# A change to a kernel

A Trainium2 kernel in Tile. Each change is traced through the code before it is run; then its result is given, and at the end why.

## The inputs

From the reference program:

~~~python
D_MODEL = 1024
BATCH = 1
SEQ = 2048
DEPTH = 1
D_PLE = 256
GRID_W = 64
D_SSM = 512
SSM_GROUP = 16
N_SSM_GROUPS = D_SSM // SSM_GROUP
SSM_STATE = 64
DT_MIN = 1e-3
DT_MAX = 1e-1
D_NA = 512
NA_HEADS = 8
NA_HEAD_DIM = D_NA // NA_HEADS
NA_ROWS_MAX = 8
NA_COLS = 16
D_MIX = D_SSM + D_NA
D_IN_PROJ = 2 * D_SSM + 4 * D_NA
EPS = 1e-6
kernel_name = "hybrid_s5_natten_sandwich_ple_encoder"
_drawn_inputs = setup_inputs
def setup_inputs(seed: int = 0) -> dict:
    key = jax.random.key(seed)
    ks = jax.random.split(key, 24)
    f32 = jnp.float32
    G, P, H = N_SSM_GROUPS, SSM_STATE, SSM_GROUP
    nrm = lambda kk, shape, s: jax.random.normal(kk, shape, f32) * s
    n_idx = jnp.arange(P, dtype=f32)
    return {
        "x": nrm(ks[0], (BATCH, SEQ, D_MODEL), 1.0),
        "p": nrm(ks[1], (DEPTH, BATCH, SEQ, D_PLE), 1.0),
        "norm_pre": 1.0 + nrm(ks[2], (DEPTH, D_MODEL), 0.02),
        "norm_post": 1.0 + nrm(ks[3], (DEPTH, D_MODEL), 0.02),
        "w_in": nrm(ks[4], (DEPTH, D_MODEL, D_IN_PROJ), D_MODEL ** -0.5),
        "ssm_a_re": -0.5 + nrm(ks[5], (DEPTH, 2, G, P), 0.01),
        "ssm_a_im": math.pi * n_idx + nrm(ks[6], (DEPTH, 2, G, P), 0.01),
        "ssm_log_dt": jax.random.uniform(ks[7], (DEPTH, 2, G), f32,
                                         minval=math.log(DT_MIN), maxval=math.log(DT_MAX)),
        "ssm_b_re": nrm(ks[8], (DEPTH, 2, G, P, H), H ** -0.5),
        "ssm_b_im": nrm(ks[9], (DEPTH, 2, G, P, H), H ** -0.5),
        "ssm_c_re": nrm(ks[10], (DEPTH, 2, G, H, P), P ** -0.5),
        "ssm_c_im": nrm(ks[11], (DEPTH, 2, G, H, P), P ** -0.5),
        "ssm_d": nrm(ks[12], (DEPTH, G, H), 1.0),
        "w_glu": nrm(ks[13], (DEPTH, D_SSM, D_SSM), D_SSM ** -0.5),
        "b_glu": nrm(ks[14], (DEPTH, D_SSM), 0.01),
        "na_rpb": nrm(ks[15], (DEPTH, NA_HEADS, 2 * NA_ROWS_MAX - 1, 2 * NA_COLS - 1), 0.02),
        "w_out": nrm(ks[16], (DEPTH, D_MIX, D_MODEL), D_MIX ** -0.5),
        "w_ple": nrm(ks[17], (DEPTH, D_PLE, D_MODEL), D_PLE ** -0.5),
        "ple_norm": 1.0 + nrm(ks[18], (DEPTH, D_MODEL), 0.02),
        "w_ple_gate": nrm(ks[19], (DEPTH, D_MODEL, D_MODEL), D_MODEL ** -0.5),
    }
def setup_inputs(seed=0):
    import zlib
    import numpy as np
    out = dict(_drawn_inputs(seed))
    spreads = {}
    factors = {'norm_post': 15.007,
     'ssm_a_re': 200.0,
     'b_glu': 8.0,
     'na_rpb': 8.0,
     'ple_norm': 110.069,
     'ssm_b_re': 2.847,
     'ssm_b_im': 2.842,
     'ssm_c_re': 2.823,
     'ssm_c_im': 2.821}
    for name, (base, spread) in spreads.items():
        noise = np.random.default_rng([zlib.crc32(name.encode()), seed]).standard_normal(out[name].shape)
        drawn = base * np.exp(spread * noise) if base else spread * noise
        out[name] = __import__('jax').numpy.asarray(drawn.astype(out[name].dtype))
    for name, factor in factors.items():
        out[name] = (out[name] * factor).astype(out[name].dtype)
    return out
~~~

## The kernel

This version passes the check below. Parts that the changes do not touch are left out, as marked.

~~~python
import itertools
import math
from contextlib import ExitStack
import numpy as np
import concourse.bass as bass
import concourse.tile as tile
from concourse import mybir
F32 = mybir.dt.float32
F32R = mybir.dt.float32r
I32 = mybir.dt.int32
AF = mybir.ActivationFunctionType
ALU = mybir.AluOpType
PSUM = bass.MemoryType.PSUM
DRAM = bass.MemoryType.DRAM
S = 2048
DM = 1024
KT = DM // 128
G = 32
H = 16
T = 8
FAC = T + 1
NTAB = T + 2
NCH = S // T
NPR = NCH // 2
FINE, COARSE = 16, NPR // 16
NROT = FINE + COARSE + 1
GB = 2
NB = G // GB
GD = 2 * GB
EPS = 1e-6
RATE = (8.9, 12.1)
STEPS = 64
# ... lines 33 to 37 left out
def ap_of(t, offset, dims):
    return bass.AP(t.tensor, t.offset + offset, dims)
class Layer:
    def __init__(self, ctx, tc, a):
        self.ctx, self.tc, self.nc, self.a = ctx, tc, tc.nc, a
    def rsqrt_small(self, pool, v, shape, tag):
# ... lines 44 to 48 left out
        nc.vector.tensor_scalar(r.bitcast(I32), i, -1, 0x5F3759DF, ALU.mult, ALU.add)
        for _ in range(3):
            nc.vector.tensor_mul(t, r, r)
            nc.vector.scalar_tensor_tensor(t, t, -0.5, v, ALU.mult, ALU.mult)
            nc.vector.scalar_tensor_tensor(r, t, 1.5, r, ALU.add, ALU.mult)
        return r
    def slot(self, tag, n, shape=(128, 4096), dt=F32):
        return self.xp.tile(list(shape), dt, tag=tag, name=n, bufs={"A": 5, "B": 2, "C": 1}[tag])
    class Ring:
        def __init__(self, slot, off, shape, n):
            self.size = math.prod(shape)
            self.views = [self.shaped(slot[:, off + i * self.size : off + (i + 1) * self.size], shape) for i in range(n)]
# ... lines 61 to 69 left out
            self.at = (self.at + 1) % len(self.views)
            return self.views[self.at]
    def setup(self):
        nc, tc, a, ctx = self.nc, self.tc, self.a, self.ctx
        self.const = ctx.enter_context(tc.tile_pool(name="const", bufs=1))
        self.dram = ctx.enter_context(tc.tile_pool(name="dram", bufs=1, space=DRAM))
        c = self.const
        self.ps = ctx.enter_context(tc.tile_pool(name="ps", bufs=1, space=PSUM))
# ... lines 78 to 83 stand in the diff
        self.u_scr = [d.tile([128, T, NCH], F32, name=f"u_scr{m}") for m in range(4)]
        self.y_scr = [d.tile([4, 128, T, 64], F32, name=f"y_scr{b}") for b in range(4)]
        self.q_scr = [d.tile([128, S], F32, name=f"q_scr{m}") for m in range(4)]
        self.kk_scr = [d.tile([128, S], F32, name=f"kk_scr{m}") for m in range(4)]
        self.v_scr = [d.tile([4, 4, 128, 128], F32, name=f"v_scr{m}") for m in range(4)]
        self.zn_scr = [d.tile([128, 4, 512], F32, name=f"zn_scr{b}") for b in range(4)]
        self.zs_scr = [d.tile([128, 4, 512], F32, name=f"zs_scr{b}") for b in range(4)]
        self.k_scr = [d.tile([H, GB, 240], F32, name=f"k_scr{n}") for n in range(NB)]
        self.tab_scr = d.tile([128, NB, NTAB, 2, GD], F32, name="tab_scr")
        self.rot_scr = d.tile([128, NB, 2, GD, NROT], F32, name="rot_scr")
        self.ys_scr = [d.tile([128, 4, 512], F32, name=f"ys_scr{b}") for b in range(4)]
        self.yn_scr = [d.tile([128, 4, 512], F32, name=f"yn_scr{b}") for b in range(4)]
# ... lines 96 to 101 stand in the diff
        self.xh.append(self.slot(th, f"xh{b}", (128, KT, 512), F32R))
        self.xl.append(self.slot(tl, f"xl{b}", (128, KT, 512), F32R))
        xl, xh = self.xl[b], self.xh[b]
        xt = a["xT"].rearrange("(k p) t -> p k t", p=128)
        for k in range(KT):
            xr = self.xs.tile([128, 512], F32, tag="xr", name="xr", bufs=4)
            nc.sync.dma_start(xr, xt[:, k, 512 * b : 512 * b + 512])
            g = self.gpre[:, k : k + 1]
            nc.scalar.activation(xh[:, k, :], xr, AF.Copy, scale=g)
            nc.vector.scalar_tensor_tensor(xl[:, k, :], xr, g, xh.bitcast(F32)[:, k, :], ALU.mult, ALU.subtract)
            if k % 2:
                yield
    def row_sums(self, b):
        nc = self.nc
        ss = self.xs.tile([128, 4, 2], F32, tag="ss", name="ss", bufs=2)
        for i, e in itertools.product(range(4), range(2)):
# ... lines 118 to 123 left out
        nc.vector.tensor_scalar(var, var, 1.0 / DM, EPS, ALU.mult, ALU.add)
        return self.rsqrt_small(self.xs, var, [128, 4], "rx")
    def row_scale(self, b, r):
# ... lines 127 to 132 left out
        nc.scalar.copy(self.rbc[:, 512 * b : 512 * b + 512], pb)
    def w_tiles(self, pool):
        return [pool.tile([128, KT, 128], F32R, tag=t, name=t) for t in ("wh", "wl")]
    def load_half(self, w, col, half, mul=1.0):
        nc = self.nc
        wh, wl = w
        sl = slice(4 * half, 4 * half + 4)
        wr = self.rp.tile([128, 4, 128], F32, tag="raw", name="wr", bufs=2)
        nc.sync.dma_start(wr, self.a["w_in"].rearrange("(k p) c -> p k c", p=128)[:, sl, col : col + 128])
        nc.scalar.mul(wh[:, sl], wr, mul)
        nc.vector.scalar_tensor_tensor(wl[:, sl], wr, mul, wh.bitcast(F32)[:, sl], ALU.mult, ALU.subtract)
    def load_w(self, col, pool=None, mul=1.0):
        w = self.w_tiles(pool or self.wp)
# ... lines 146 to 148 left out
    def dense(self, *args, **kw):
        return self.run_steps(self.dense_steps(*args, **kw))
    @staticmethod
    def run_steps(steps):
        while True:
            try:
                next(steps)
            except StopIteration as e:
                return e.value
    def dense_steps(self, w, b, banks=4, tag=None):
        nc = self.nc
        wh, wl = w
        ps = self.bank(banks) if tag is None else self.tagged(tag)
        n = 0
        for k in range(KT):
            for st, mv in ((wh, self.xh[b]), (wh, self.xl[b]), (wl, self.xh[b])):
                nc.tensor.matmul(ps, st[:, k, :], mv[:, k, :], start=n == 0, stop=n == 3 * KT - 1)
                n += 1
                yield
        return ps
    def bank(self, n=3):
        self.nbank = (self.nbank + 1) % n
        return self.tagged(("pm", "pm", "pm", "pv")[self.nbank])
    def tagged(self, t):
        return self.ps.tile([128, 512], F32, tag=t, name="pd", bufs={"pm": 3, "pv": 1}.get(t, 2))
    def ps2(self, tag):
        return self.ps.tile([128, 512], F32, tag=tag, name="p_" + tag, bufs=2)
    def project(self, col, evac, out=None):
        w = self.load_w(col, mul=0.125 if 1024 <= col < 1536 else 1.0)
        for b in range(4):
            ps = self.dense(w, b)
            if b == 0 and out is not None:
                with self.tc.issue_after(self.last_pe()):
                    self.ssm_out(*out)
            evac(b, ps, self.rbc[:, 512 * b : 512 * b + 512])
    def start(self):
        nc, a = self.nc, self.a
        w = [self.w_tiles(self.xs if m == 2 else self.wp) for m in range(3)]
        x = self.load_x(0)
        for half in range(2):
            for m in range(3):
# ... lines 190 to 192 left out
                if m != 1:
                    next(x, None)
# ... lines 195 to 201 left out
        for b in range(4):
            if b < 3:
                self.run_steps(self.load_x(b + 1))
            r = self.row_sums(b)
            ps = []
            for m in range(3):
                ps.append(self.dense(w[m], b, tag=("pv", "qk", "qk")[m] if b % 2 else "pm"))
# ... lines 209 to 212 left out
    def ev_u(self, m):
        def f(b, ps, rb):
            nc = self.nc
            t = self.ev.tile([128, T, 64], F32, tag="ev", name="ev_u")
            nc.vector.tensor_mul(
                t[:, ::-1, :], ps.rearrange("p (c t) -> p t c", t=T), rb.rearrange("p (c t) -> p t c", t=T)
            )
            nc.sync.dma_start(self.u_scr[m][:, :, 64 * b : 64 * b + 64], t)
        return f
    def ev_z(self, scr, m, mul):
        def f(b, ps, rb):
            nc = self.nc
            t = self.ev.tile([128, 512], F32, tag="ev", name="ev_z")
            nc.vector.scalar_tensor_tensor(t, ps, mul, rb, ALU.mult, ALU.mult)
# ... lines 227 to 233 stand in the diff
            nc = self.nc
            t = self.ev.tile([128, 512], F32, tag="ev", name="ev_q")
            v = lambda z: z.rearrange("p (r j c) -> p j r c", j=4, c=16)
            nc.vector.tensor_mul(t.rearrange("p (j r c) -> p j r c", j=4, c=16), v(ps), v(rb))
            nc.sync.dma_start(self.q_scr[m][:, 512 * b : 512 * b + 512], t)
        return f
    def rotated(self, t, ps, rb):
# ... lines 241 to 244 left out
    def rot_rows(self, b):
        for lo in (0, 4):
            row = (8 * b + lo - 4) % 32
            yield slice(64 * lo, 64 * lo + 256), slice(64 * row, 64 * row + 256)
    def ev_k(self, m):
        def f(b, ps, rb):
# ... lines 251 to 253 left out
            for s, d in self.rot_rows(b):
                nc.sync.dma_start(self.kk_scr[m][:, d], t[:, s])
        return f
    def ev_v(self, m):
        def f(b, ps, rb):
# ... lines 259 to 261 left out
            w3 = lambda x: ap_of(x, 56, [list(x.ap[0]), [64, 8], [-56, 2], [1, 8]])
# ... lines 263 to 268 left out
            nc.scalar.copy(vt, pt.rearrange("p (i c) -> p i c", i=4))
            v = self.v_scr[m].rearrange("i j p d -> i p j d")
# ... lines 271 to 273 left out
    def ssm_tables(self):
# ... lines 275 to 277 left out
        p, c = self.gt, self.st
# ... lines 279 to 283 left out
        nc.sync.dma_start(ld, ap_of(a["log_dt"], 0, [[0, 128], [1, N]]))
# ... lines 285 to 287 left out
        E.tensor_scalar(nsgn, sgn, -1.0, 1.0, ALU.mult, ALU.mult)
# ... lines 289 to 296 left out
        nc.scalar.activation(rot[:, :, 0, :, NROT - 1], w(t1), AF.Exp, scale=2.0 * T)
        E.tensor_mul(phi, dt, ai)
        E.tensor_scalar(k, phi, 1.0 / TWO_PI, MAGIC, ALU.mult, ALU.add)
        E.tensor_scalar(k, k, MAGIC, 1.0, ALU.subtract, ALU.mult)
# ... lines 301 to 303 left out
        for cc in (c1, c2, c3):
            E.tensor_scalar(t1, k, -cc, 1.0, ALU.mult, ALU.mult)
# ... lines 306 to 310 left out
        V.tensor_scalar(ab, phi, -1.0, None, ALU.mult)
        V.tensor_max(ab, ab, phi)
        nc.scalar.activation(cos, ab, AF.Sin, scale=-1.0, bias=hpi)
# ... lines 314 to 316 left out
        rpt = lambda k0, n, ri: ap_of(tab, (k0 * 2 + ri) * GD, [list(tab.ap[0]), [NTAB * 2 * GD, NB], [0, n], [1, GD]])
# ... lines 318 to 323 left out
        E.tensor_scalar(w(nre), one(1, 0), -1.0, 1.0, ALU.add, ALU.mult)
# ... lines 325 to 336 left out
        E.tensor_scalar(one(FAC, 1), w(t1), sgn, 1.0, ALU.mult, ALU.mult)
        def cmul(src, by, dst, n, ent, rpt):
            if n > 2:
                cmul(src, by, dst, 2, ent, rpt)
                return cmul(src + 2, by, dst + 2, n - 2, ent, rpt)
            t = [p.tile([128, NB, 2, GD], F32, tag=f"cm{i}", name=f"cm{i}")[:, :, 0:n, :] for i in range(4)]
            for o, x, y in zip(t, (0, 1, 0, 1), (0, 1, 1, 0)):
                E.tensor_mul(o, ent(src, n, x), rpt(by, n, y))
# ... lines 345 to 348 left out
        E.tensor_scalar(ent(0, T + 1, 1), ent(0, T + 1, 1), sgn, 1.0, ALU.mult, ALU.mult)
        nc.sync.dma_start(self.tab_scr, tab)
        rent = lambda k0, n, ri: rot[:, :, ri, :, k0 : k0 + n].rearrange("p n g k -> p n k g")
        rrpt = lambda k0, n, ri: ap_of(rot, ri * GD * NROT + k0,
# ... lines 353 to 357 left out
        for ri, x in enumerate((cos, sin)):
            E.tensor_scalar(rot[:, :, ri, :, 1], w(x), 1.0, 1.0, ALU.mult, ALU.mult)
# ... lines 360 to 363 left out
        cmul(1, 8, 9, 4, rent, rrpt)
        cmul(5, 8, 13, 3, rent, rrpt)
        cmul(8, 8, FINE + 1, 1, rent, rrpt)
        for n in (1, 2, 4):
            cmul(FINE + 1, FINE + n, FINE + n + 1, min(n, COARSE - 1 - n), rent, rrpt)
        E.tensor_scalar(rot[:, :, 1, :, :], rot[:, :, 1, :, :], sgn, 1.0, ALU.mult, ALU.mult)
        nc.sync.dma_start(self.rot_scr, rot)
# ... lines 371 to 376 stand in the diff
        tab = w.tile([128, NTAB, 2, GD], F32, tag="tab", name="tab", bufs=2)
        nc.sync.dma_start(tab, self.tab_scr[:, n])
        rt = w.tile([128, 2, GD, NROT], F32, tag="rt", name="rt", bufs=2)
        nc.sync.dma_start(rt, self.rot_scr[:, n])
        raw = w.tile([128, 4, GD, H], F32, tag="raw", name="raw", bufs=1)
        nc.sync.dma_start(raw, a["bc"][:, n])
        sh = [128, GD, H]
# ... lines 384 to 386 left out
        E.tensor_mul(y1, raw[:, 0], bc(0))
        E.tensor_mul(y2, raw[:, 1], bc(1))
        E.tensor_add(y1, y1, y2)
        nc.vector.stream_shuffle(y2, y1, SWAP)
        E.tensor_scalar(raw[:, 2:4], raw[:, 2:4], self.nsgn, 1.0, ALU.mult, ALU.mult)
        et = w.tile([128, GD, T, H], F32, tag="et", name="et", bufs=1)
        gt = w.tile([128, GD, T + 1, H], F32, tag="gt", name="gt", bufs=2)
        tmp = w.tile([128, GB, T + 1, H], F32, tag="gtmp", name="gtmp", bufs=1)
        def gen(out, x1, x2, d, k0, step, cnt):
            sel = slice(GB * d, GB * d + GB)
            sh4 = [128, GB, cnt, H]
            co = lambda ri: ap_of(tab, k0 * 2 * GD + ri * GD + GB * d,
                                  [list(tab.ap[0]), [1, GB], [step * 2 * GD, cnt], [0, H]])
# ... lines 400 to 405 left out
        gen(et, y1, y2, 0, 0, 1, T)
        gen(et, y1, y2, 1, T - 1, -1, T)
        gen(gt, raw[:, 2], raw[:, 3], 0, 0, 1, T + 1)
        gen(gt, raw[:, 2], raw[:, 3], 1, T, -1, T + 1)
        ru = w.tile([128, 2, GD, COARSE, FINE], F32, tag="ru", name="ru", bufs=2)
        rt2 = w.tile([128, GD, COARSE, FINE], F32, tag="gtmp", name="rt2", bufs=1)
        fine = lambda ri: rt[:, ri, :, 0:FINE].unsqueeze(2).to_broadcast([128, GD, COARSE, FINE])
        coarse = lambda ri: rt[:, ri, :, FINE : FINE + COARSE].unsqueeze(3).to_broadcast([128, GD, COARSE, FINE])
# ... lines 414 to 419 left out
        pw = self.ps2("qk")
        for i in range(GD):
            nc.tensor.transpose(pw[:, 128 * i : 128 * i + 128], et[:, i].rearrange("p t h -> p (t h)"), self.ident)
        win = w.tile([128, GD, 128], F32, tag="win", name="win", bufs=2)
        nc.scalar.copy(win, pw.rearrange("p (g s) -> p g s", g=GD))
        pk = self.ps2("qk")
        kal = self.ev.tile([H, GB, 240], F32, tag="ev", name="kal")
        for g in range(GB):
# ... lines 428 to 430 left out
            nc.tensor.matmul(pg[:, 112:240], y1[:, g, :], gt[:, g, :T, :].rearrange("p t h -> p (t h)"),
                             start=False, stop=g == GB - 1, skip_group_check=True)
        nc.scalar.copy(kal, pk[0:H, 0 : 240 * GB].rearrange("p (g x) -> p g x", g=GB))
        for g in range(GB):
            col = GB * n + g
            nc.vector.scalar_tensor_tensor(kal[:, g, 112:128], self.ident[0:H, 0:H], self.dcol[:, col : col + 1],
                                           kal[:, g, 112:128], ALU.mult, ALU.add)
        m = w.tile([128, GB, 128], F32, tag="m", name="m", bufs=2)
        nc.sync.dma_start(self.k_scr[n], kal)
        nc.sync.dma_start(m, ap_of(self.k_scr[n], 0, [[16, T], [GB * 240, H], [240, GB], [1, 128]]))
        return tab, rt, ru, win, gt, m
    def ssm_scan(self, n, tab, rt, ru, win, gt, m):
# ... lines 443 to 450 left out
        rev = lambda t, base: ap_of(t, base + NCH - 1, [list(t.ap[0]), [-1, NCH]])
        for d in range(2):
# ... lines 453 to 456 left out
            nc.scalar.copy(x[:, GB * d : GB * d + GB, 1:], pv.rearrange("p (g c) -> p g c", g=GB))
# ... lines 458 to 461 left out
        def times(src, re, im, op, n=NPR, out=None):
            sw, t = new("sw")[:, :, 0:n], new("t")[:, :, 0:n] if out is None else out
            V.stream_shuffle(sw, src, SWAP)
            V.tensor_mul(t, src, re)
# ... lines 466 to 468 left out
        step = lambda ri, n: tab[:, T, ri, :].unsqueeze(2).to_broadcast([128, GD, n])
        V.tensor_add(two, two, times(one, step(0, NPR), step(1, NPR), ALU.add))
        v = times(two, f3(ru[:, 0]), f3(ru[:, 1]), ALU.subtract)
        for i in range(GD):
            V.tensor_tensor_scan(v[:, i], rt[:, 0, i, NROT - 1 : NROT].to_broadcast([128, NPR]), v[:, i], 0.0, ALU.mult, ALU.add)
        times(v, f3(ru[:, 0]), f3(ru[:, 1]), ALU.add, out=two)
        nx = NPR - 1
        V.tensor_add(one[:, :, 1:], one[:, :, 1:], times(two[:, :, 0:nx], step(0, nx), step(1, nx), ALU.add, nx))
        return n, m, u, gt, x, rev
    def ssm_out(self, n, m, u, gt, x, rev):
        nc, w = self.nc, self.sw
        py = self.ps2("qk")
        for g in range(GB):
# ... lines 482 to 484 left out
            nc.tensor.matmul(o, gt[:, GB + g, :T, :].rearrange("p t h -> p (t h)"), rev(x, (GB + g) * (NCH + 1)),
# ... lines 486 to 488 left out
        for g in range(GB):
            gg = GB * n + g
            for b in range(4):
                nc.sync.dma_start(
                    self.y_scr[b][gg // 8, 16 * (gg % 8) : 16 * (gg % 8) + 16].rearrange("h t c -> t h c"),
                    y[:, g, 64 * b : 64 * b + 64],
                )
    def phase1(self):
        tc, nc = self.tc, self.nc
        self.es1 = es = ExitStack()
        P = lambda name, bufs, **kw: es.enter_context(tc.tile_pool(name=name, bufs=bufs, **kw))
        self.st = P("st", 1)
        self.rbc = self.st.tile([128, S], F32, name="rbc")
        self.wp = P("wp", 2)
        self.ev = P("ev", 3)
        with tc.tile_pool(name="xs", bufs=1) as self.xs, tc.tile_pool(name="gt", bufs=1) as self.gt:
# ... lines 505 to 509 left out
        jobs += [(2560 + 128 * m, self.ev_z(self.zn_scr, m, 0.5)) for m in range(4)]
        jobs.append((512, self.ev_z(self.zs_scr, 0, 0.25)))
        with tc.tile_pool(name="sw", bufs=1) as self.sw:
# ... lines 513 to 517 left out
        self.rt = self.ctx.enter_context(tc.tile_pool(name="rt", bufs=1, side="right"))
        tail = P("tail", 1)
        ws = [self.load_w(512 + 128 * m, tail if m == 3 else None) for m in range(1, 4)]
        self.tail = [(w, self.ev_z(self.zs_scr, m + 1, 0.25)) for m, w in enumerate(ws)]
        for b in range(2):
            for _ in self.zs(b):
                pass
    def zs(self, b):
        for w, ev in self.tail:
            ps = yield from self.dense_steps(w, b, 3)
            ev(b, ps, self.rbc[:, 512 * b : 512 * b + 512])
    def glu_weights(self):
# ... lines 530 to 566 stand in the diff
                for k in range(4):
                    for st, mv in ((self.wgh, gh), (self.wgh, gl), (self.wgl, gh)):
                        nc.tensor.matmul(ps, st[:, k, 128 * m : 128 * m + 128], mv[:, k, :], start=n == 0, stop=n == 11)
# ... lines 570 to 581 stand in the diff
        s5 = self.rt.tile([128, 4096], F32, tag="P", name="na4", bufs=1)
        s6 = self.rt.tile([128, 4096], F32, tag="D", name="na5", bufs=1)
        self.b_bm = R(s1, 0, (2, 3, 512), 1) + R(s2, 0, (2, 3, 512), 1)
        self.b_q, self.b_y = R(s1, 3072, (512,), 2), R(s2, 3072, (512,), 2)
        self.b_k, self.b_v = R(s3, 0, (1024,), 2), R(s3, 2048, (8, 128), 2)
        self.b_s, self.b_zn = R(s4, 0, (512,), 6), R(s4, 3072, (512,), 2)
        self.b_pt = R(s5, 0, (2048,), 2) + R(s6, 0, (2048,), 2)
    def na_units(self):
        nc, a = self.nc, self.a
        unit = 0
        for blocks in ((1, 2), (3, 0)):
            for hp in range(4):
                kind = None
                for n, i in enumerate(blocks):
                    it = (0, 1, 1, 2)[i]
                    kt = (1, None, None, 0)[i]
# ... lines 598 to 629 stand in the diff
        n, rows = (512, ((0, 16),)) if kt is None else (384, ((8 * kt, 8), (8 - 4 * kt, 4)))
        at = 0
        for r0, nr in rows:
            for par in range(2):
                own = slice(64 * par, 64 * par + 64)
                kk = k[own]
                mv = ap_of(kk, max(16 * (j - 1), 0) + 64 * r0,
# ... lines 637 to 639 left out
        for par in range(2):
            s = self.b_s()[:, 0:n]
            mn, sm, rs = (c.tile([128, 1], F32, tag=t, name=t, bufs=8) for t in ("mn", "sm", "rs"))
            nc.vector.tensor_tensor_reduce(out=s, in0=ps[par][:, 0:n], in1=bm[:, par, (0, 1, 1, 2)[j], 0:n], scale=-1.0,
                                           scalar=3e38, op0=ALU.add, op1=ALU.min, accum_out=mn)
            nc.scalar.activation(s, s, AF.Exp, bias=mn, scale=-1.0, accum_out=sm)
            nc.vector.reciprocal(rs, sm)
            nc.gpsimd.tensor_scalar(s, s, rs, 1.0, ALU.mult, ALU.mult)
            out.append(s)
        return out
    def turn(self, j, ss, pts, kt):
        nc = self.nc
        for s, pT in zip(ss, pts):
            pt = self.ps2("pt")
            n = 512 if kt is None else 384
            for x in range(0, n, 128):
                nc.tensor.transpose(pt[:, x : x + 128], s[:, x : x + 128], self.ident)
            nc.scalar.copy(pT[:, n * j : n * j + n], pt[:, 0:n])
    def weigh(self, po, jk, v, pts, kt, first, last):
        (qa, ha), (qb, hb) = ((0, 1), (3, 1)) if jk == 3 else ((jk, int(jk > 0)), (jk + 1, 0))
        n, wide = (512, 2) if kt is None else (384, 1)
        at = lambda q, h: n * q + 128 * wide * h
        for rb in range(wide):
            for par in range(2):
                own = slice(64 * par, 64 * par + 64)
                pw = po[own]
                o = ap_of(pw, 128 * qa, [list(pw.ap[0]), [128 * (qb - qa), 2], [1, 128]])
                pT = pts[par]
                mv = ap_of(pT, at(qa, ha) + 128 * rb, [list(pT.ap[0]), [at(qb, hb) - at(qa, ha), 2], [1, 128]])
                self.nc.tensor.matmul(o, v[:, 4 * (rb if kt is None else kt) + jk, own], mv,
                                      start=first and rb == 0, stop=last and rb == wide - 1, skip_group_check=True)
    def weigh_rest(self, po, j, v, pts, kt):
        for par in range(2):
            own = slice(64 * par, 64 * par + 64)
            self.nc.tensor.matmul(po[own, 128 * j : 128 * j + 128], v[:, 4 - 4 * kt + j, own],
# ... lines 675 to 681 stand in the diff
        def turn(t):
            if 0 <= t < STEPS:
                u, j, ss, pp = st[t]
                run(self.turn, j, ss, pp, u[6])
# ... lines 686 to 692 stand in the diff
                    st[t] = (u, j, self.scores(j, u[1], u[2], u[4], u[6]), pts)
# ... lines 694 to 700 stand in the diff
                    run(self.weigh, self.po, (j - 1) % 4, v, pp, kt, n == 1, False)
                    if kt is not None:
                        for jj in js[0 if n == 1 else n : n + 1]:
                            run(self.weigh_rest, self.po, jj, v, pp, kt)
                if n == 3:
# ... lines 706 to 736 stand in the diff
        for es, k in itertools.product(halves, range(nk)):
            for n, (st, mv) in enumerate(((xh, wh), (xh, wl), (xl, wh))):
                for e in es:
                    nc.tensor.matmul(ps[e], st[:, k, :], mv[k][:, 512 * e : 512 * e + 512],
                                     start=k == 0 and n == 0, stop=k == nk - 1 and n == 2)
                    yield
    def rstd_rows(self, srcs, junk, tag, mul=None):
        nc, p = self.nc, self.mp
        n = len(srcs)
        w = DM // n
        ss = p.tile([128, n], F32, tag=tag + "ss", name=tag + "ss", bufs=2)
        for e, src in enumerate(srcs):
            nc.scalar.activation(junk[:, w * e : w * e + w], src, AF.Square, accum_out=ss[:, e : e + 1])
        var = p.tile([128, 1], F32, tag=tag + "var", name=tag + "var", bufs=2)
        if n == 2:
            nc.vector.tensor_add(var, ss[:, 0:1], ss[:, 1:2])
        nc.vector.tensor_scalar(var, var if n == 2 else ss, 1.0 / DM, EPS, ALU.mult, ALU.add)
        r = self.rsqrt_small(p, var, [128, 1], tag)
# ... lines 755 to 794 stand in the diff
        order = [4 * i + t for i in (1, 2, 3, 0) for t in range(4)]
        beside = self.beside(order)
        self.attended = 0
        due = [0.0]
        def fill(t):
            due[0] += 2 * RATE[0 if t < STEPS // 2 + 4 else 1]
            while due[0] >= 1:
                due[0] -= 1
                with tc.issue_after(self.last_pe()):
                    next(beside, None)
        self.na_buffers()
        for _ in range(AHEAD):
# ... lines 807 to 816 stand in the diff
        self.e_t, self.e_th = R(s1, 0, (DM,), 2), R(s1, 2048, (DM,), 2)
        self.plen = self.slot("C", "plen")[:, 0:DM]
        nc.sync.dma_start(self.plen, ap_of(a["plen"], 0, [[0, 128], [1, DM]]))
        nxt = self.ple_in(order[0])
        for n, t in enumerate(order):
            cur = nxt
            if n < 15:
                nxt = self.ple_in(order[n + 1])
            self.ple_out(t, *cur, gw, pw, n == 15)
    def ple_in(self, t):
        nc, a = self.nc, self.a
        p = self.mp
        h1 = self.e_h1()
        xt = p.tile([128, DM], F32, tag="y", name="xt", bufs=2)
        nc.sync.dma_start(h1, self.o_scr[t])
        pr = self.e_pr()
        ph, pl = (p.tile([128, 2, 128], F32R, tag="th", name=n, bufs=4) for n in ("ph", "pl"))
        nc.sync.dma_start(pr, a["pT"].rearrange("(k p) t -> p k t", p=128)[:, :, 128 * t : 128 * t + 128])
        nc.scalar.copy(ph, pr)
        nc.vector.tensor_sub(pl, pr, ph.bitcast(F32))
        hh, hl = (p.tile([128, KT, 128], F32R, tag=n, name=n, bufs=2) for n in ("yh", "yl"))
        r = self.rstd_rows([h1], xt, "rm")
        nc.sync.dma_start(xt, a["x"][128 * t : 128 * t + 128, :])
        nc.vector.scalar_tensor_tensor(h1, h1, r, self.npost, ALU.mult, ALU.mult)
        nc.vector.tensor_add(h1, h1, xt)
        for q in range(2):
# ... lines 843 to 847 left out
            nc.scalar.copy(hh[:, 4 * q : 4 * q + 4], p4)
            nc.vector.tensor_sub(hl[:, 4 * q : 4 * q + 4], p4, hh.bitcast(F32)[:, 4 * q : 4 * q + 4])
        return h1, ph, pl, hh, hl
    def ple_out(self, t, h1, ph, pl, hh, hl, gw, pw, last):
        nc, a, p = self.nc, self.a, self.mp
        pe = [self.ps2("qk") for e in range(2)]
        self.run_steps(self.mm_tok(pe, ph, pl, *pw))
        e_ = self.e_t()
        r = self.rstd_rows(pe, e_, "re", mul=0.5)
        for e in range(2):
            sl = slice(512 * e, 512 * e + 512)
            nc.vector.scalar_tensor_tensor(e_[:, sl], pe[e], r, self.plen[:, sl], ALU.mult, ALU.mult)
        pg = [self.bank(4) for e in range(2)]
        self.run_steps(self.mm_tok(pg, hh, hl, *gw, halves=((0,), (1,)) if last else ((0, 1),)))
        th = self.e_th()
        for e in range(2):
            sl = slice(512 * e, 512 * e + 512)
            nc.scalar.activation(th[:, sl], pg[e], AF.Tanh, scale=0.5)
            nc.vector.scalar_tensor_tensor(th[:, sl], th[:, sl], 1.0, e_[:, sl], ALU.add, ALU.mult)
            if last:
                nc.vector.tensor_add(th[:, sl], th[:, sl], h1[:, sl])
                nc.sync.dma_start(a["out"][128 * t : 128 * t + 128, sl], th[:, sl])
        if not last:
            nc.gpsimd.tensor_add(th, th, h1)
            nc.sync.dma_start(a["out"][128 * t : 128 * t + 128, :], th)
# ... lines 873 to 876 left out
IN_ORDER = ["x", "xT", "pT", "gpre", "npost", "plen", "w_in", "w_glu", "b_glu", "w_out", "w_ple", "w_gate",
            "a_re", "a_im", "log_dt", "bc", "ssm_d", "bias", "ident", "sgn"]
def biases(rpb):
    out = np.full((4, 2, 3, 3, 128, 512), -BIG, np.float32)
    for it, i in enumerate((0, 1, 3)):
        for jt, j in enumerate((0, 1, 3)):
            qr, qc = (8 * i + np.arange(128) // 16)[:, None], (16 * j + np.arange(128) % 16)[:, None]
            r0, c0 = np.clip(qr - 4, 0, 24), np.clip(qc - 8, 0, 48)
            r = np.concatenate([np.stack(np.meshgrid(np.arange(2), x, np.arange(16), indexing="ij"), -1).reshape(-1, 3)
                                for x in ((np.arange(8, 16), np.arange(4, 8)), (np.arange(16),),
                                          (np.arange(8), np.arange(8, 12)))[it]])
            half, rr, cc = r.T
# ... lines 889 to 891 left out
            out[:, :, it, jt][:, :, at[0], at[1]] = rpb[:, (kr - qr + 7)[at], (kc - qc + 15)[at]].reshape(4, 2, -1)
    return np.ascontiguousarray(out.transpose(0, 2, 4, 1, 3, 5))
def lay_out(inp):
    f = lambda v: np.ascontiguousarray(v)
    z = {k: np.asarray(v) for k, v in inp.items()}
    st = lambda re, im: np.stack([re.reshape(4, 16, *re.shape[1:]), im.reshape(4, 16, *im.shape[1:])], 1).reshape(
# ... lines 898 to 901 left out
    a_re, a_im = (gdo(z[k][0]).T for k in ("ssm_a_re", "ssm_a_im"))
# ... lines 903 to 906 left out
    return {
        "x": f(z["x"][0]), "xT": f(z["x"][0].T), "pT": f(z["p"][0, 0].T),
        "gpre": f(z["norm_pre"][0].reshape(8, 128).T), "npost": f(z["norm_post"][0]), "plen": f(z["ple_norm"][0]),
        "w_in": f(z["w_in"][0]), "w_glu": f(z["w_glu"][0]), "b_glu": f(z["b_glu"][0].reshape(4, 128).T),
        "w_out": f(z["w_out"][0]), "w_ple": f(z["w_ple"][0]), "w_gate": f(z["w_ple_gate"][0]),
# ... lines 912 to 930 left out
~~~

## The check

Each version is built for the chip and then run in the instruction-level simulator with its race detector on. The run must end, and the outputs must be finite and agree with the reference within bounds. A version can fail by a data race, a semaphore race, a deadlock, NaN or inf, wrong values, a read of memory that it has not written, or a refusal by the build. The simulator fills memory that was never written with NaN and refuses most reads of bytes that still belong to an earlier tile. Tile gives a tile its slot at its first write; tiles of one tag take their slots in the order in which the code first writes them, while other ready work may be reordered; a deadlock over slots is found when the kernel is built.

## Change 1, to the kernel above

~~~diff
--- before.py
+++ after.py
@@ -78,6 +78,7 @@
         self.xp = ctx.enter_context(tc.tile_pool(name="xp", bufs=1))
         self.rp = ctx.enter_context(tc.tile_pool(name="rp", bufs=1))
         self.nbank = -1
+        self.step, self.stores = None, []
         self.ident = c.tile([128, 128], F32, name="ident")
         self.gpre = c.tile([128, KT], F32, name="gpre")
         d = self.dram
@@ -96,6 +97,25 @@
         self.o_scr = [d.tile([128, DM], F32, name=f"o_scr{t}") for t in range(16)]
     def last_pe(self):
         return next(i for i in reversed(self.nc.cur_bb.bb.instructions) if i.engine == mybir.EngineType.PE)
+    def load(self, out, in_):
+        if self.step is None:
+            self.nc.sync.dma_start(out, in_)
+        else:
+            with self.tc.issue_after(self.last_of(mybir.EngineType.SP)):
+                self.nc.sync.dma_start(out, in_)
+    def store(self, out, in_, then=lambda: None):
+        if self.step is None:
+            self.nc.sync.dma_start(out, in_)
+            then()
+        else:
+            self.stores.append((self.step, out, in_, then))
+    def flush(self, step):
+        while self.stores and self.stores[0][0] < step:
+            _, out, in_, then = self.stores.pop(0)
+            self.load(out, in_)
+            then()
+    def last_of(self, engine):
+        return next(i for i in reversed(self.nc.cur_bb.bb.instructions) if i.engine == engine)
     def load_x(self, b):
         nc, a = self.nc, self.a
         th, tl = ("AA", "AA", "AB", "BC")[b]
@@ -227,7 +247,7 @@
             th = self.ev.tile([128, 512], F32, tag="ev", name="ev_th")
             nc.scalar.activation(th, t, AF.Tanh, scale=0.5 / mul)
             nc.vector.scalar_tensor_tensor(t, th, 1.0, t, ALU.add, ALU.mult)
-            nc.sync.dma_start(scr[b][:, m], t)
+            self.store(scr[b][:, m], t)
         return f
     def ev_q(self, m):
         def f(b, ps, rb):
@@ -371,6 +391,8 @@
         self.nsgn = nsgn
         self.dcol = c.tile([H, G], F32, name="dcol")
         nc.sync.dma_start(self.dcol, a["ssm_d"])
+        self.bg = c.tile([128, 4], F32, name="bg")
+        nc.sync.dma_start(self.bg, a["b_glu"])
     def ssm_gen(self, n):
         nc, a, w = self.nc, self.a, self.sw
         E = nc.gpsimd
@@ -530,37 +552,64 @@
         nc, a = self.nc, self.a
         w = self.slot("B", "glu_w").bitcast(F32R)
         self.wgh, self.wgl = (w[:, o : o + 2048].rearrange("p (k c) -> p k c", k=4) for o in (0, 2048))
-        for k in range(4):
-            wr = self.rp.tile([128, 512], F32, tag="raw", name="raw", bufs=2)
-            nc.sync.dma_start(wr, a["w_glu"][128 * k : 128 * k + 128, :])
-            nc.scalar.copy(self.wgh[:, k], wr)
-            nc.vector.tensor_sub(self.wgl[:, k], wr, self.wgh.bitcast(F32)[:, k])
-        bg = self.const.tile([128, 4], F32, name="bg")
-        nc.sync.dma_start(bg, a["b_glu"])
         self.bgh = self.const.tile([128, 4], F32, name="bgh")
-        nc.vector.tensor_scalar(self.bgh, bg, 0.5, None, ALU.mult)
+        nc.vector.tensor_scalar(self.bgh, self.bg, 0.5, None, ALU.mult)
+        rows = [(a["w_glu"][128 * k : 128 * k + 128, :], self.wgh[:, k], self.wgl[:, k]) for k in range(4)]
+        yield from self.pieces(rows)
+    def pieces(self, rows):
+        nc = self.nc
+        rows, raws = iter(rows), []
+        def load():
+            row = next(rows, None)
+            if row is not None:
+                r = self.rp.tile([128, 512], F32, tag="raw", name="raw", bufs=2)
+                self.load(r, row[0])
+                raws.append((r, *row[1:]))
+        load()
+        load()
+        while raws:
+            yield
+            r, h, l = raws.pop(0)
+            nc.scalar.copy(h, r)
+            nc.vector.tensor_sub(l, r, h.bitcast(F32))
+            load()
+    def beside_of(self, steps, pieces, every):
+        for n, _ in enumerate(steps):
+            if n % every == 0:
+                next(pieces, None)
+            yield
+        for _ in pieces:
+            pass
     def glu_buffers(self):
         x = self.slot("A", "glu_x")
-        self.g_set = [x[:, o : o + 1024].rearrange("p (k c) -> p k c", k=4) for o in (0, 1024, 2048)]
-    def glu(self, b):
+        g, gh, gl = (x[:, o : o + 1024].rearrange("p (k c) -> p k c", k=4) for o in (0, 1024, 2048))
+        self.g_sets = [(g, gh.bitcast(F32R), gl.bitcast(F32R))]
+    def glu_more_buffers(self):
+        p = self.mp
+        g = p.tile([128, 4, 256], F32, tag="y", name="g", bufs=2)
+        self.g_sets.append((g, *(p.tile([128, 4, 256], F32R, tag=n, name="g" + n, bufs=2) for n in ("yh", "yl"))))
+        zs = [p.tile([128, 2, 512], F32, tag=n, name="zs", bufs=2) for n in ("o", "o", "y", "yh")]
+        self.zs_ring = itertools.cycle([z[:, e] for z in zs for e in range(2)])
+    def glu_in(self, b, t):
+        nc = self.nc
+        g, gh, gl = self.g_sets[t // 4]
+        self.load(g.rearrange("p k (t c) -> p k t c", t=4), self.y_scr[b][:, :, t : t + 4].rearrange("k p t c -> p k t c"))
+        nc.scalar.copy(gh, g)
+        nc.vector.tensor_sub(gl, g, gh.bitcast(F32))
+        return g, gh, gl
+    def zs_in(self, b):
+        zs = [next(self.zs_ring) for m in range(4)]
+        for m in range(4):
+            self.load(zs[m], self.zs_scr[b][:, m])
+        return zs
+    def glu(self, blocks, first, pieces):
         nc, p = self.nc, self.mp
-        zs = [p.tile([128, 2, 512], F32, tag="o", name="zs", bufs=2) for _ in range(2)]
-        for e in range(2):
-            nc.sync.dma_start(zs[e], self.zs_scr[b][:, 2 * e : 2 * e + 2])
-        for t in (0, 4):
-            if t:
-                g = p.tile([128, 4, 256], F32, tag="y", name="g", bufs=2)
-                gh, gl = (p.tile([128, 4, 256], F32R, tag=n, name="g" + n, bufs=2) for n in ("yh", "yl"))
-            else:
-                g, gh, gl = self.g_set
-                gh, gl = gh.bitcast(F32R), gl.bitcast(F32R)
-            nc.sync.dma_start(g.rearrange("p k (t c) -> p k t c", t=4), self.y_scr[b][:, :, t : t + 4].rearrange("k p t c -> p k t c"))
-            nc.scalar.copy(gh, g)
-            nc.vector.tensor_sub(gl, g, gh.bitcast(F32))
-            v = [z.rearrange("p m (c t) -> p m t c", t=T)[:, :, t : t + 4] for z in zs]
-            for e in range(2):
-                ge = g[:, 2 * e : 2 * e + 2].rearrange("p m (t c) -> p m t c", t=4)
-                nc.gpsimd.tensor_mul(v[e], v[e], ge)
+        parts = [(b, t) for b in blocks for t in (0, 4)]
+        nxt, zn = first, self.zs_in(blocks[0])
+        for i, (b, t) in enumerate(parts):
+            g, gh, gl = nxt
+            if t == 0:
+                zs = zn
             for m in range(4):
                 ps = self.bank()[:, 0:256]
                 n = 0
@@ -570,12 +619,18 @@
                         n += 1
                         if n % 2:
                             yield
+                if m == 0 and i + 1 < len(parts):
+                    nxt = self.glu_in(*parts[i + 1])
+                    if t:
+                        zn = self.zs_in(parts[i + 1][0])
+                next(pieces, None)
+                v = zs[m].rearrange("p (c t) -> p t c", t=T)[:, t : t + 4]
+                nc.gpsimd.tensor_mul(v, v, g[:, m].rearrange("p (t c) -> p t c", t=4))
                 th = p.tile([128, 256], F32, tag="th", name="th", bufs=4)
                 nc.scalar.activation(th, ps, AF.Tanh, scale=0.5, bias=self.bgh[:, m : m + 1])
-                vm = v[m // 2][:, m % 2]
-                nc.vector.scalar_tensor_tensor(vm, th.rearrange("p (t c) -> p t c", t=4), 1.0, vm, ALU.add, ALU.mult)
-        for e in range(2):
-            nc.sync.dma_start(self.ys_scr[b][:, 2 * e : 2 * e + 2], zs[e])
+                nc.vector.scalar_tensor_tensor(v, th.rearrange("p (t c) -> p t c", t=4), 1.0, v, ALU.add, ALU.mult)
+                if t:
+                    self.store(self.ys_scr[b][:, m], zs[m])
     def na_buffers(self):
         R = self.Ring
         s1, s2, s3, s4 = (self.slot("A", f"na{n}") for n in range(4))
@@ -598,32 +653,34 @@
                     if it != kind:
                         bm, kind = self.b_bm(), it
                         nk = 512 if it == 1 else 384
-                        nc.sync.dma_start(bm[:, :, :, 0:nk], a["bias"][hp, it][:, :, :, 0:nk])
+                        self.load(bm[:, :, :, 0:nk], a["bias"][hp, it][:, :, :, 0:nk])
                     q, k, v, zn = self.b_q(), self.b_k(), self.b_v(), self.b_zn()
-                    nc.sync.dma_start(q, self.q_scr[hp][:, 512 * i : 512 * i + 512])
+                    self.load(q, self.q_scr[hp][:, 512 * i : 512 * i + 512])
                     for lo, rows in ((0, slice(i - 1, i + 1)),) if i else ((0, slice(3, 4)), (1, slice(0, 1))):
                         c = slice(512 * rows.start, 512 * rows.stop)
-                        nc.sync.dma_start(k[:, 512 * lo : 512 * lo + c.stop - c.start], self.kk_scr[hp][:, c])
-                    if it == 1:
-                        nc.sync.dma_start(v, self.v_scr[hp][i - 1 : i + 1].rearrange("i j p d -> p (i j) d"))
-                    else:
-                        nc.sync.dma_start(v[:, 4 * kt : 4 * kt + 4], self.v_scr[hp][0 if i == 0 else 2].rearrange("j p d -> p j d"))
-                        vl = v[:, 4 - 4 * kt : 8 - 4 * kt]
-                        rest = self.v_scr[hp][3][:, 64 * kt : 64 * kt + 64].rearrange("j p d -> p j d")
-                        nc.sync.dma_start(vl[0:64, 1:4], rest[:, 0:3])
-                        nc.sync.dma_start(vl[64:128, 1:4], rest[:, 1:4])
-                        nc.sync.dma_start(vl[0:64, 0:1], rest[:, 0:1])
-                        nc.sync.dma_start(vl[64:128, 0:1], rest[:, 3:4])
-                    nc.sync.dma_start(zn, self.zn_scr[i][:, hp])
+                        self.load(k[:, 512 * lo : 512 * lo + c.stop - c.start], self.kk_scr[hp][:, c])
+                    def rest(i=i, hp=hp, kt=kt, v=v, zn=zn):
+                        if kt is None:
+                            self.load(v, self.v_scr[hp][i - 1 : i + 1].rearrange("i j p d -> p (i j) d"))
+                        else:
+                            self.load(v[:, 4 * kt : 4 * kt + 4], self.v_scr[hp][0 if i == 0 else 2].rearrange("j p d -> p j d"))
+                            vl = v[:, 4 - 4 * kt : 8 - 4 * kt]
+                            src = self.v_scr[hp][3][:, 64 * kt : 64 * kt + 64].rearrange("j p d -> p j d")
+                            self.load(vl[0:64, 1:4], src[:, 0:3])
+                            self.load(vl[64:128, 1:4], src[:, 1:4])
+                            self.load(vl[0:64, 0:1], src[:, 0:1])
+                            self.load(vl[64:128, 0:1], src[:, 3:4])
+                        self.load(zn, self.zn_scr[i][:, hp])
                     js = [(unit + j) % 4 for j in range(4)]
                     unit += 1
                     def done(po, zn=zn, hp=hp, i=i, n=n):
                         y = self.b_y()
                         t4 = lambda x: x.rearrange("p (r j c) -> p j r c", j=4, c=16)
                         nc.vector.tensor_mul(t4(y), po.rearrange("p (j r c) -> p j r c", j=4, c=16), t4(zn))
-                        nc.sync.dma_start(self.yn_scr[i][:, hp], y)
-                        self.attended += n
-                    yield js, q, k, v, bm, done, kt
+                        def stored():
+                            self.attended += n
+                        self.store(self.yn_scr[i][:, hp], y, stored)
+                    yield js, q, k, v, bm, done, kt, rest
     def scores(self, j, q, k, bm, kt):
         nc, c = self.nc, self.const
         ps, out = [self.ps2("qk") for _ in range(2)], []
@@ -675,7 +732,8 @@
                                   pts[par][:, 384 * j + 256 : 384 * j + 384], start=False, stop=False, skip_group_check=True)
     def attention(self, fill):
         units = self.na_units()
-        st, pe = {}, [None]
+        st = {}
+        unit = next(units)
         def run(f, *args):
             with self.tc.issue_after(self.last_pe()):
                 f(*args)
@@ -686,7 +744,7 @@
         def score(t):
             if t < STEPS:
                 if t % 4 == 0:
-                    self.unit = next(units), [self.b_pt() for _ in range(2)]
+                    self.unit = unit, [self.b_pt() for _ in range(2)]
                 u, pts = self.unit
                 j = u[0][t % 4]
                 with self.tc.issue_after(self.last_pe()):
@@ -694,7 +752,7 @@
         def product(t):
             if 0 <= t < STEPS:
                 n = t % 4
-                (js, _, _, v, _, done, kt), j, _, pp = st.pop(t)
+                (js, _, _, v, _, done, kt, _), j, _, pp = st.pop(t)
                 if n == 0:
                     self.po = self.ps.tile([128, 512], F32, tag="pv", name="po", bufs=1)
                 else:
@@ -706,31 +764,33 @@
                     run(self.weigh, self.po, j, v, pp, kt, False, True)
                     done(self.po)
         for t in range(0, STEPS + 4, 2):
+            self.step = t
+            self.flush(t)
+            if t % 4 == 0 and t < STEPS:
+                unit[7]()
             turn(t - 2)
             score(t)
             product(t - 4)
             product(t - 3)
             turn(t - 1)
             score(t + 1)
+            if t % 4 == 0:
+                unit = next(units, None)
             fill(t)
-    def split_rows(self, src, k, h, l):
-        nc = self.nc
-        for e in range(2):
-            sl = slice(512 * e, 512 * e + 512)
-            r = self.rp.tile([128, 512], F32, tag="raw", name="raw", bufs=2)
-            nc.sync.dma_start(r, src[128 * k : 128 * k + 128, sl])
-            nc.scalar.copy(h[:, sl], r)
-            nc.vector.tensor_sub(l[:, sl], r, h.bitcast(F32)[:, sl])
-    def out_weights(self, src, slots):
-        hs, ls = [], []
-        for k2, t in enumerate(slots):
-            t = t.bitcast(F32R)
-            for e in range(2):
-                h, l = (t[:, DM * n : DM * n + DM] for n in (2 * e, 2 * e + 1))
-                self.split_rows(src, 2 * k2 + e, h, l)
-                hs.append(h)
-                ls.append(l)
-        return hs, ls
+        self.flush(STEPS + 4)
+        self.step = None
+    def out_weights(self, src, slots, hs, ls):
+        def rows():
+            for k2, t in enumerate(slots):
+                t = (self.slot(t, f"wo{k2}") if isinstance(t, str) else t).bitcast(F32R)
+                for e in range(2):
+                    h, l = (t[:, DM * n : DM * n + DM] for n in (2 * e, 2 * e + 1))
+                    hs.append(h)
+                    ls.append(l)
+                    for sl in (slice(0, 512), slice(512, DM)):
+                        k = 128 * (2 * k2 + e)
+                        yield src[k : k + 128, sl], h[:, sl], l[:, sl]
+        return self.pieces(rows())
     def mm_tok(self, ps, xh, xl, wh, wl, halves=((0, 1),)):
         nc = self.nc
         nk = len(wh)
@@ -755,40 +815,55 @@
         if mul is not None:
             nc.vector.tensor_scalar(r, r, mul, None, ALU.mult)
         return r
-    def mix_tile(self, t, banks):
-        nc, a, p = self.nc, self.a, self.mp
+    def mix_in(self, t):
+        nc, p = self.nc, self.mp
         i, c = t // 4, 128 * (t % 4)
         y = p.tile([128, KT, 128], F32, tag="y", name="y", bufs=2)
         for n, scr in enumerate((self.ys_scr[i], self.yn_scr[i])):
-            nc.sync.dma_start(y[:, 4 * n : 4 * n + 4], scr[:, :, c : c + 128])
+            self.load(y[:, 4 * n : 4 * n + 4], scr[:, :, c : c + 128])
         yh = p.tile([128, KT, 128], F32R, tag="yh", name="yh", bufs=2)
         yl = p.tile([128, KT, 128], F32R, tag="yl", name="yl", bufs=2)
         nc.scalar.copy(yh, y)
         nc.vector.tensor_sub(yl, y, yh.bitcast(F32))
-        ps = [self.bank(banks) for e in range(2)]
-        yield from self.mm_tok(ps, yh, yl, self.woh, self.wol)
-        o = p.tile([128, DM], F32, tag="o", name="o", bufs=2)
-        nc.scalar.copy(o[:, 0:512], ps[0])
-        nc.vector.tensor_copy(o[:, 512:], ps[1])
-        nc.sync.dma_start(self.o_scr[t], o)
+        return yh, yl
+    def mix_tiles(self, tiles, banks):
+        nc, p = self.nc, self.mp
+        nxt = self.mix_in(tiles[0])
+        for n, t in enumerate(tiles):
+            yh, yl = nxt
+            ps = [self.bank(banks) for e in range(2)]
+            steps = self.mm_tok(ps, yh, yl, self.woh, self.wol, halves=((0,), (1,)))
+            for _ in range(8):
+                next(steps)
+                yield
+            if n + 1 < len(tiles):
+                nxt = self.mix_in(tiles[n + 1])
+            yield from steps
+            o = p.tile([128, DM], F32, tag="o", name="o", bufs=2)
+            nc.vector.tensor_copy(o[:, 0:512], ps[0])
+            nc.scalar.copy(o[:, 512:], ps[1])
+            self.store(self.o_scr[t], o)
     def beside(self, order):
         tc, nc, a = self.tc, self.nc, self.a
         yield from self.zs(2)
-        self.glu_weights()
         self.glu_buffers()
-        yield from self.zs(3)
+        first = self.glu_in(1, 0)
+        yield from self.beside_of(self.zs(3), self.glu_weights(), 12)
+        self.flush(STEPS + 4)
         self.es1.close()
         self.mp = self.ctx.enter_context(tc.tile_pool(name="mp", bufs=1, reuse_waits="tile"))
-        for b in (1, 2, 3, 0):
-            yield from self.glu(b)
+        self.glu_more_buffers()
         self.npost = self.mp.tile([128, DM], F32, name="npost")
-        self.nc.sync.dma_start(self.npost, ap_of(a["npost"], 0, [[0, 128], [1, DM]]))
-        self.woh, self.wol = self.out_weights(
-            a["w_out"], [self.slot("B", "wo0"), self.slot("C", "wo1"), self.slot("A", "wo2"), self.slot("B", "wo3")])
+        self.load(self.npost, ap_of(a["npost"], 0, [[0, 128], [1, DM]]))
+        self.woh, self.wol = [], []
+        pieces = self.out_weights(a["w_out"], ("B", "C", "A", "B"), self.woh, self.wol)
+        yield from self.glu((1, 2, 3, 0), first, itertools.islice(pieces, 7))
+        for _ in pieces:
+            yield
+            yield
         while self.attended < 4:
             yield
-        for t in order[:8]:
-            yield from self.mix_tile(t, 3)
+        yield from self.mix_tiles(order[:8], 3)
     def phase23(self):
         tc, nc, a = self.tc, self.nc, self.a
         R = self.Ring
@@ -807,10 +882,10 @@
             next(beside)
         self.attention(fill)
         self.run_steps(beside)
-        gw = self.out_weights(a["w_gate"], [self.slot("A", f"wg{n}") for n in range(4)])
-        pw = self.out_weights(a["w_ple"], [self.rt.tile([128, 4096], F32, tag="P", name="wp", bufs=1)])
-        for t in order[8:]:
-            self.run_steps(self.mix_tile(t, 4))
+        gw, pw = ([], []), ([], [])
+        self.run_steps(self.out_weights(a["w_gate"], [self.slot("A", f"wg{n}") for n in range(4)], *gw))
+        self.run_steps(self.out_weights(a["w_ple"], [self.rt.tile([128, 4096], F32, tag="P", name="wp", bufs=1)], *pw))
+        self.run_steps(self.mix_tiles(order[8:], 4))
         s0 = self.rt.tile([128, 4096], F32, tag="D", name="p3", bufs=1)
         s1 = self.slot("B", "p3e")
         self.e_h1, self.e_pr = R(s0, 0, (DM,), 3), R(s0, 3072, (2, 128), 2)
~~~

### Trace

1. Hunks in order.
   - `setup`: adds `self.step` and `self.stores`.
   - `load`/`store`/`flush`/`last_of`: chain SP DMAs to the last SP instruction and defer stores by a step.
   - `ev_z`: its store may be deferred (tag "ev", 3 buffers).
   - `ssm_tables`: loads `self.bg`.
   - `glu_weights`, `pieces`, `beside_of`: weights are split row by row through tag "raw" (2 buffers).
   - `glu_buffers`, `glu_more_buffers`, `glu_in`, `zs_in`, `glu`: two g sets, a ring of eight zs views over tags "o", "o", "y", "yh", and a store per m.
   - `na_units`: loads of v and zn move into `rest`; the yn store is deferred with a callback.
   - `attention`: fetches a unit ahead and flushes each step.
   - `out_weights`: a generator, with slots B, C, A, B taken lazily.
   - `mix_in`/`mix_tiles`: prefetch, halves one at a time. `beside` and `phase23` follow suit.

2. New names. `self.bg` is allocated from `c`, and in `ssm_tables` the line is `p, c = self.gt, self.st`. Does the pool die before the read? `st` closes at `self.es1.close()`. The only read, `tensor_scalar(self.bgh, self.bg, 0.5, ...)`, runs at the first `next` of `glu_weights`, inside `beside_of(self.zs(3), ...)`, ahead of the close. `bgh` itself is in `const`. Sixteen bytes per partition move from `const` to `st`, so the sum while both live is unchanged.

3. Unit tuple. It now has eight entries, `js, q, k, v, bm, done, kt, rest`. `product` unpacks eight; `score` uses u[0], u[1], u[2], u[4], u[6]; `turn` uses u[6]; `unit[7]()` is `rest`. `next(units, None)` first gives None at t=60, and at t=64 `t < STEPS` guards both uses. `rest` and `done` bind their views as default arguments.

4. Attention rings. Unit u+1's q, k and bm are loaded at t=4u, after `score(4u+1)`. The other view belonged to unit u-1, whose last score was at 4u-1, so the overwrite comes after every reader in the code. For v and zn, `rest` runs at t=4u into the view of unit u-2. That unit's last step is 4u-5, multiplied by `product(t-3)` at t=4u-2, and `done` runs there too. All readers are already emitted, so Tile orders the write behind them. y: `done` of unit u runs at t=4u+6, the store is flushed at 4u+8, and the same ring view is written again eight steps after the first write. In time.

5. Deferred ev stores. `ev_z` takes two "ev" tiles per call. Calls are 24 yields apart (24 matmuls); a fill consumes 2*8.9 = 17.8 yields, so a `flush` falls between consecutive calls. With three slots, t of one call plus t and th of the next fit regardless. Before the pool closes, `self.flush(STEPS + 4)` empties the list. That also places the zs_scr[2] and zs_scr[3] stores before any `zs_in` reads them.

6. zs ring. Block 1 takes views 0-3, block 2 views 4-7, block 3 views 0-3, block 0 views 4-7. Is a store ever emitted after the next load into its view? Block 1's last store comes at the end of part 1. `zs_in(3)` runs in part 3 after its m=0, that is 24+6 = 30 yields later. The widest fill is 24.2 yields, so a flush occurs between. The next pair of blocks has the same spacing.

7. g sets. Part i uses `g_sets[t // 4]`, alternating. `glu_in(*parts[i+1])` is called in part i after m=0, writing the set of part i-1, whose last reads (matmuls and gpsimd multiplies) came earlier. Shapes: `zs[m].rearrange("p (c t) -> p t c")[:, t:t+4]` is [128,4,64]; `g[:, m]` becomes [128,4,64]. Both are SBUF, legal for GpSimd, and the tanh takes PSUM on ScalarE. The product z*g*(tanh+1) matches the old one.

8. Slot tags, the deadlock suspicion. "raw": `pieces` loads two, then converts one before loading a third. `glu_weights` is drained by `beside_of` before `out_weights` begins. Slot B: glu_w follows the end of zs(2), which frees xl2; wo0 follows zs(3), which frees xh3; wo3 needs glu_w free. Which rows are touched during `glu`? `islice(pieces, 7)` processes rows 0-5 and loads rows 2-7 beyond the first two, so at most row 7 (slot C) is fetched. Row 8 asks for slot A only in the trailing loop, after the last glu read of glu_x and glu_w. A then holds four na tiles and wo2: five. C's earlier owner xl3 ended with zs(3).

9. mp tags. "y" holds g and one zs tile; "yh" the g high part and one zs tile. The first mix tile can reuse g's slots, free after part 7. The second mix tile can take the zs slots, whose last ys stores are deferred. If no other slot of the tag came free and `mix_in` were emitted first, the load chained on SP would wait for a store placed behind it: a deadlock. Count: the last stores are queued at call 72+72+192+1 = 337 of `beside`. Nine remaining pieces give 18 yields, so mixing starts no sooner than call 355, and eight yields later, at call 363, the second `mix_in` comes. The distance is 26 calls; a fill makes at most 25. A flush always lies between, whatever AHEAD is; that margin is thin but holds. After attention `step` is None and stores go out at once.

10. DRAM order for the mix. `order[:8]` reads ys_scr and yn_scr of blocks 1 and 2. yn: `attended` rises only in `stored`, called after the store is emitted, and reaches 4 at flush(36). ys of blocks 1 and 2 were flushed parts earlier. The remaining tiles run after `self.flush(STEPS + 4)`. o: tile n's store against tile n+2's write is 96 yields apart. o_scr reads in `ple_in` follow everything.

11. mix matmuls. With `halves=((0,), (1,))` each e runs its own start and stop in its own "pm" tile, so one group's clearing of has_written (the Trainium skill's PSUM page says it covers the whole bank) cannot touch the other. `woh` holds eight entries before the first call, so the bound on k is right. y, yh and yl have two buffers, and tile n+1 replaces tile n-1, whose matmuls are emitted.

12. SP chaining. Each edge points from a later instruction to an earlier SP one. Does an earlier load wait for something later? Steps 4 to 11 show every slot or view freed by instructions already emitted. In `last_of` the search finds an SP DMA, since loads precede attention. The Trainium skill's DMA page says two DMAs on one queue are not ordered; the edge claims only issue order, and data order through DRAM tiles and SBUF is left to Tile's dependencies, emitted write before read.

13. Weighing. No fault is found. The riskiest access is the second mix tile's write, if it goes into the slots of the zs tiles with deferred stores. It is closed by the 26-call gap made by the two `yield` lines after `for _ in pieces` and the eight steps in `mix_tiles`. A residual risk is deadlock from unseen lines such as AHEAD or the scheduler's handling of the SP chain. The forecast is a pass.

Verdict before the run: it passes the check (chance of passing: 85 in 100).

### Result

The version passed the check. It also gave the right result on a Trainium2 chip.

## Why change 1 passed

A near version deadlocked:

~~~text
DeadlockException: Deadlock detected!
Tile p3_9916 (needed by I-9924, InstDMACopy from kernel.py::907) is waiting for a slot of tag 'D' of pool 'rt' (bufs=1); all of that tag's slots are held by na5_5628.
Tile plen_9918 (needed by I-9919, InstDMACopy from kernel.py::892) is waiting for a slot of tag 'C' of pool 'xp' (bufs=1); all of that tag's slots are held by wo1_6526.
Tile wo2_6691 (needed by I-6809, InstTensorCopy from kernel.py::572) is waiting for a slot of tag 'A' of pool 'xp' (bufs=5); all of that tag's slots are held by glu_x_5967, na0_5623, na1_5624, na2_5625, na3_5626.
[cut]
~~~

From that version to this one:

~~~diff
--- before.py
+++ after.py
@@ -559,20 +559,22 @@
     def pieces(self, rows):
         nc = self.nc
-        raws = []
-        for n, (src, h, l) in enumerate(itertools.chain(rows, [(None,) * 3] * 2)):
-            if src is not None:
+        rows, raws = iter(rows), []
+        def load():
+            row = next(rows, None)
+            if row is not None:
                 r = self.rp.tile([128, 512], F32, tag="raw", name="raw", bufs=2)
-                self.load(r, src)
-                raws.append((r, h, l))
-            if n >= 1:
-                if n > 1 or src is None:
-                    yield
-            if len(raws) == 2 or (src is None and raws):
-                r, h, l = raws.pop(0)
-                nc.scalar.copy(h, r)
-                nc.vector.tensor_sub(l, r, h.bitcast(F32))
+                self.load(r, row[0])
+                raws.append((r, *row[1:]))
+        load()
+        load()
+        while raws:
+            yield
+            r, h, l = raws.pop(0)
+            nc.scalar.copy(h, r)
+            nc.vector.tensor_sub(l, r, h.bitcast(F32))
+            load()
     def beside_of(self, steps, pieces, every):
         for n, _ in enumerate(steps):
-            if n % every == every - 1:
+            if n % every == 0:
                 next(pieces, None)
             yield
@@ -856,5 +858,5 @@
         self.woh, self.wol = [], []
         pieces = self.out_weights(a["w_out"], ("B", "C", "A", "B"), self.woh, self.wol)
-        yield from self.glu((1, 2, 3, 0), first, itertools.islice(pieces, 14))
+        yield from self.glu((1, 2, 3, 0), first, itertools.islice(pieces, 7))
         for _ in pieces:
             yield
~~~

The weakest place is which `w_out` rows are written while `glu` still runs. `slot` gives tag "A" five buffers; four hold `na0` to `na3`, the fifth `glu_x`, read and rewritten until part 6, the last with t=0. Rows come four per tile: 0-3 in `wo0`, 4-7 in `wo1`, 8 first in `wo2`, tag "A". `itertools.islice(pieces, 7)` converts rows 0-5 and loads up to row 7, so `wo2` is first written in the trailing `for _ in pieces`, after every `glu_x` access.

The near version took 14. Its k-th `next` converts row k-1 and loads row k+1, so row 8 is converted at the ninth, in part 2 after m=0, with parts 4 and 6 still to refill `glu_x`. The message says so: `wo2_6691` waits for tag 'A', held by `glu_x_5967` and the four na tiles. The likely closing link, since the message is cut: row 10's raw load needs row 8's buffer, and `issue_after` in `load` chains part 4's `glu_in` load behind it. The `p3` and `plen` lines are likely downstream.

The rule is from the code (bufs 5, slot at first write) and the message: a tile must not need a slot whose holder is released only by work ordered behind it.

The trace in hindsight. The deciding step is 8: it counts rows 0-5 converted, row 7 the last loaded, and puts row 8's "A" slot after the last `glu_x` read; the near message names that slot. Step 9's 337, 355, 363 and gap of 26 against at most 25 recount correctly.

One false step, 11: "in its own "pm" tile". With `banks` 4, for `order[8:]`, `bank` returns "pv" every fourth call; the two tiles are still distinct, so its conclusion stands. Step 6's 24.2 is what one fill adds to `due`; with the remainder carried over a fill can make 25 calls, as step 9 says, still under 30.

Step 12's SP edges and the hidden AHEAD were open; the build and run settle them for this version. That `last_of` finds an SP DMA follows from the code: `unit = next(units)` in `attention` issues plain `nc.sync` loads while `self.step` is still None.

To carry over. When weight conversion is moved beside running work through a lazy generator, count the row converted at each `next` and check that no tile is first written while the holder of its tag's last slot still has accesses to come that are ordered behind that write.
